# A change to a kernel

A Trainium2 kernel in raw Bass. Each change is traced through the code before it is run; then its result is given, and at the end why.

## The inputs

From the reference program:

~~~python
D_MODEL = 1024
BATCH = 1
SEQ = 256
DEPTH = 2
EPS = 1e-6
ROPE_THETA = 10000.0
D_FF = 2816
CONV_K = 4
BLOCK = 128
D_MIX = 2 * D_MODEL
SSD_WIDTH = D_MIX // 2
SSD_HEAD_DIM = 64
SSD_HEADS = SSD_WIDTH // SSD_HEAD_DIM
SSD_GROUPS = 2
SSD_STATE = 128
SSD_CONV_DIM = SSD_WIDTH + 2 * SSD_GROUPS * SSD_STATE
SSD_CHUNK = 128
ML_WIDTH = D_MIX - SSD_WIDTH
ML_HEADS = 4
ML_V_DIM = ML_WIDTH // ML_HEADS
ML_QK_DIM = ML_V_DIM // 2
ML_CHUNK = 128
HY_SPLITS = (SSD_WIDTH, SSD_CONV_DIM, SSD_HEADS, ML_HEADS * ML_QK_DIM, ML_HEADS * ML_QK_DIM,
             ML_WIDTH, ML_WIDTH, ML_HEADS, ML_HEADS)
HY_IN = sum(HY_SPLITS)
ATT_HEAD_DIM = 64
ATT_HEADS = D_MODEL // ATT_HEAD_DIM
IDX_HEADS = ATT_HEADS // 2
IDX_DIM = ATT_HEAD_DIM
TOPK_MAX = 256
SA_SPLITS = (ATT_HEADS * ATT_HEAD_DIM, ATT_HEAD_DIM, ATT_HEAD_DIM, IDX_HEADS * IDX_DIM, IDX_DIM, IDX_HEADS)
SA_IN = sum(SA_SPLITS)
N_EVEN = (DEPTH + 1) // 2
N_ODD = DEPTH // 2
GRID_W = 64
NA_HEADS = 8
NA_HEAD_DIM = 64
def setup_inputs(seed=0):
    out = dict(first_inputs(seed))
    for name, value in second_inputs(seed + 1).items():
        if name != "x":
            out[name + "_2"] = value
    return out
def setup_inputs(seed=0):
    import zlib
    import numpy as np
    out = dict(_drawn_inputs(seed))
    spreads = {}
    factors = {'hy_conv_b': 2.89,
     'hy_d_skip': 3.611,
     'hy_igate_bias': 64.0,
     'hy_mlstm_norm': 3.438,
     'sa_q_norm': 8.0,
     'sa_k_norm': 8.0,
     'na_q_norm_2': 8.0,
     'na_k_norm_2': 8.0,
     'na_rpb_2': 5.971,
     'gla_gf_up_2': 2.669,
     'gla_gf_bias_2': 22.546,
     'gla_gb_bias_2': 43.04,
     'gla_out_norm_2': 3.886,
     'mla_cq_norm_2': 8.0,
     'mla_ckv_norm_2': 8.0,
     'mla_q_norm_2': 8.0,
     'mla_k_norm_2': 8.0,
     'ffn2_norm_2': 2.696,
     'gla_gb_up_2': 8.0}
    for name, (base, spread) in spreads.items():
        noise = np.random.default_rng([zlib.crc32(name.encode()), seed]).standard_normal(out[name].shape)
        drawn = base * np.exp(spread * noise) if base else spread * noise
        out[name] = __import__('jax').numpy.asarray(drawn.astype(out[name].dtype))
    for name, factor in factors.items():
        out[name] = (out[name] * factor).astype(out[name].dtype)
    return out
~~~

## The kernel

This version passes the check below. Parts that the changes do not touch are left out, as marked.

~~~python
from contextlib import ExitStack
import concourse.bass as bass
import numpy as np
from concourse import mybir
F32 = mybir.dt.float32
F32R = mybir.dt.float32r
BF16 = mybir.dt.bfloat16
I32 = mybir.dt.int32
ALU = mybir.AluOpType
ACT = mybir.ActivationFunctionType
AX = mybir.AxisListType
P = 128
S = 256
TT = S // P
D = 1024
KD = D // P
FF = 2816
DEPTH = 2
EPS = 1e-6
NEG = -1e30
TAKEN_KEY = -3e38
# ... lines 22 to 25 left out
COLS = 256
# ... lines 27 to 34 left out
ML_H = 4
# ... lines 36 to 46 left out
SA_H, SA_IH, SA_D = 16, 8, 64
SA_IN = SA_H * SA_D + 2 * SA_D + SA_IH * SA_D + SA_D + SA_IH
SA_K, SA_V, SA_QI = 1024, 1088, 1152
SA_KI, SA_WI = SA_QI + SA_IH * SA_D, SA_QI + SA_IH * SA_D + SA_D
SA_TILES = (4, 5, 6, 0, 1, 2, 3)
SA_W = [min(COLS, SA_IN - i * COLS) for i in SA_TILES]
SA_ROW = P + S
# ... lines 54 to 59 left out
MLA_H, MLA_NOPE, MLA_R, MLA_DV = 4, 128, 64, 128
# ... lines 61 to 68 left out
G_CW, G_CB, G_SSD, G_ML, G_GLA, G_CQ, G_CKV = 96, 144, 156, 164, 172, 174, 178
# ... lines 70 to 75 left out
C_ID, C_CAUS_T, C_INV = 0, 128, 256
# ... lines 77 to 86 left out
def constants():
# ... lines 88 to 99 left out
    for at, m in ((C_LE, i <= j), (C_GT, i > j), (C_GE, i >= j), (C_LT, i < j)):
        c[:, at:at + P] = same & m
    half = MLA_R // 2
# ... lines 103 to 111 left out
        self.at = {}
    def __call__(self, sem, n=1):
        self.at[sem.name] = self.at.get(sem.name, 0) + n
# ... lines 115 to 117 left out
        self.next, self.uses, self.filled = 0, [0] * 4, [0] * 4
    def take(self, by_piece=False):
        b = self.next
        self.next = (b + 1) % 4
        self.uses[b] += 1
        self.filled[b] += not by_piece
        return b
class Thread:
    def __init__(self, e, step):
        self.e, self.step = e, step
        self.see, self.banks, self.piece = Tally(), Banks(), 0
    def link(self, ins):
        ins.then_inc(self.step, 1)
        self.e.wait_ge(self.step, self.see(self.step))
    def done(self, ins, sem):
        ins.then_inc(sem, 1)
        self.e.wait_ge(sem, self.see(sem))
def two_blocks(nc, A, out):
    with ExitStack() as ctx:
        def sb(name, shape, dt=F32, where=ctx):
            return where.enter_context(nc.sbuf_tensor(name, shape, dt))
        def sem(name):
            return ctx.enter_context(nc.semaphore(name))
        xT = sb("xT", [P, KD, S])
        hT = sb("hT", [P, 2, KD, S], F32R)
# ... lines 143 to 146 left out
        parts = (part_hi, part_lo)
# ... lines 148 to 154 left out
        gated_room = ctx.enter_context(nc.sbuf_tensor("gated_room", [P, 2048], F32))
# ... lines 156 to 165 left out
        squares = sb("squares", [P, 2048])
# ... lines 167 to 173 left out
        stat = sb("stat", [P, 4, 32])
# ... lines 175 to 177 left out
        acc = ctx.enter_context(nc.psum_tensor("acc", [P, 4, 512], F32))
        bank = ctx.enter_context(nc.psum_tensor("bank", [P, 4, 512], F32))
# ... lines 180 to 186 left out
        ctx.enter_context(nc.sbuf_tensor("later_room", [P, TT * SSD_W + ML_H * S], F32))
# ... lines 188 to 219 left out
        with ExitStack() as m:
# ... lines 221 to 224 left out
            with ExitStack() as g:
                sa = sb("sa", [P, TT, SA_IN], where=g)
                sa_kd = sb("sa_kd", [P, TT, 2, P], where=g)
                sa_qT = sb("sa_qT", [P, 8, S], where=g)
                sa_kT = sb("sa_kT", [P, 1, S], where=g)
                sa_qiT = sb("sa_qiT", [P, 4, S], where=g)
                sa_kiT = sb("sa_kiT", [P, 1, S], where=g)
                sa_sc = sb("sa_sc", [P, SA_ROW], where=g)
                sa_m8 = sb("sa_m8", [P, TT, 8], where=g)
                sa_bias = sb("sa_bias", [P, SA_ROW], F32R, where=g)
                sa_ident = sb("sa_ident", [P, P], F32R, where=g)
                sa_index = sb("sa_index", [P, SA_IH, SA_ROW], where=g)
# ... lines 237 to 243 stand in the diff
            z = sb("z", [P, TT, Z_IN], where=m)
            mix = sb("mix", [P, TT, D], where=m)
            gt = sb("gt", [P, TT, D], where=m)
# ... lines 247 to 274 left out
            a_in = squares[:, 1024:2048].rearrange("p (h a n) -> p h a n", h=GLA_H, a=TT)
# ... lines 276 to 282 left out
        x_in = [sem(f"x_in{i}") for i in range(2)]
        sa_score, sa_max, sa_exp, sa_norm = sem("sa_score_full"), sem("sa_max_ready"), sem("sa_exp_ready"), sem("sa_norm_ready")
        sa_flip, sa_flipped, sa_value = sem("sa_flip_full"), sem("sa_flipped"), sem("sa_value_full")
# ... lines 286 to 291 stand in the diff
            sem("na_flip_full"), sem("na_flipped"), sem("na_value_full"), sem("na_out_hi"), sem("na_out_lo"))
        na_src, mla_src, c_squares, c_roots = sem("na_src"), sem("mla_src"), sem("c_squares"), sem("c_roots")
        gl_in, gl_log, gl_decays = sem("gl_in"), sem("gl_log"), sem("gl_decays")
# ... lines 295 to 317 left out
        norm_src, squares_ready = sem("norm_src"), sem("squares_ready")
        flip_src = sem("flip_src")
# ... lines 320 to 324 left out
        ident = const[:, C_ID:C_ID + P]
# ... lines 326 to 344 left out
        def claim(t, by_piece=False):
# ... lines 346 to 370 left out
        def split_hi(t, n, i=None):
            if n < len(PIECES):
                size = PIECES[n]
                t.e.wait_ge(raw_in[n % SLOTS], later(16 * (n // SLOTS + 1), i, 16 * LOOP // SLOTS))
                t.e.activation(part_hi[:, n % SLOTS, 0:size], raw[:, n % SLOTS, 0:size], ACT.Copy).then_inc(hi_ready, 1)
        def split_lo(t, n, i=None):
            if n < len(PIECES):
                size = PIECES[n]
                t.e.wait_ge(hi_ready, later(n + 1, i, LOOP))
                t.e.tensor_tensor(part_lo[:, n % SLOTS, 0:size], raw[:, n % SLOTS, 0:size],
                                  part_hi[:, n % SLOTS, 0:size].bitcast(F32), ALU.subtract).then_inc(lo_ready, 1)
        def next_hi(t):
            t.piece += 1
            split_hi(t, t.piece - 1 + LEAD)
# ... lines 385 to 456 left out
        def down_tile(pe, rows_hl, moving, d, first, last):
            for g, w in PASSES:
                mm = pe.matmul(acc[:, d // 2, (d % 2) * S:(d % 2 + 1) * S], rows_hl(w)[:, d * P:(d + 1) * P], moving(g),
                               start=(first and d % 2 == 0 and g + w == 0), stop=(last and g == 1),
                               skip_group_check=True)
            return mm
        def ffn_down(pe, c, s, first=False, last=False):
# ... lines 464 to 667 left out
        def root_vector(t, total, d, last_factor=False):
            dve = t.e
            o, n = total.offset % 32, total.shape[-1]
            v, y, w = (stat[:, j, o:o + n] for j in (1, 2, 3))
            t.link(dve.tensor_scalar(v, total, 1.0 / d, EPS, ALU.mult, ALU.add))
            t.link(dve.tensor_scalar(y.bitcast(I32), v.bitcast(I32), -0.5, float(0x5f3759df), ALU.mult, ALU.add))
            def weight():
                if n == 1:
                    t.link(dve.scalar_tensor_tensor(w, y, y, v, ALU.mult, ALU.mult))
                else:
                    t.link(dve.tensor_tensor(w, y, y, ALU.mult))
                    t.link(dve.tensor_tensor(w, w, v, ALU.mult))
            weight()
            t.link(dve.scalar_tensor_tensor(total, w, 0.375, w, ALU.mult, ALU.mult))
            t.link(dve.scalar_tensor_tensor(total, w, -1.25, total, ALU.mult, ALU.add))
            t.link(dve.scalar_tensor_tensor(y, total, 1.875, y, ALU.add, ALU.mult))
            weight()
            t.link(dve.tensor_scalar(w, w, -0.5, 1.5, ALU.mult, ALU.add))
            if last_factor:
                return y, w
            t.link(dve.tensor_tensor(y, y, w, ALU.mult))
            return y
# ... lines 690 to 711 left out
        def flip_tensor(t, src, n, rows_out=P, order=None):
            pe, out = t.e, []
            pe.wait_ge(flip_src, t.see(flip_src))
            for k0 in range(0, n, 2):
                b = claim(t)
                out.append((taken[b], t.banks.uses[b]))
                for k in range(k0, min(k0 + 2, n)):
                    for a in range(TT):
                        o = (k - k0) * S + a * P
                        mm = pe.transpose(bank[0:rows_out, b, o:o + P], src(k, a), ident if order is None else order)
                mm.then_inc(full[b], 1)
            return out
# ... lines 724 to 742 left out
        def flip_scalar(t, dst, n, scale=None, rows_out=P):
# ... lines 744 to 754 left out
        def flip_vector(t, dst, n, scale=None, rows_out=P):
# ... lines 756 to 759 left out
        def split_flip_scalar(t, dst, n, scale=None):
# ... lines 761 to 768 left out
        def split_flip_vector(t, dst, n, scale=None, signal=True):
# ... lines 770 to 782 left out
        def project_tensor(t, widths, feature_major=False, h_waits=None, root=False):
            pe = t.e
            for i, w in enumerate(widths):
                s = arrived(t)
                b = claim(t, by_piece=True)
                for a in range(2):
                    def product(k, p, q, first, last):
                        if feature_major:
                            return pe.matmul(bank[:, b, a * S:(a + 1) * S], slot_cols(s, q)[:, k, a * P:(a + 1) * P],
                                             hT[:, p, k, :], start=first, stop=last)
                        return pe.matmul(bank[:, b, a * COLS:a * COLS + w], hT[:, p, k, a * P:(a + 1) * P],
                                         slot_cols(s, q, w)[:, k, :], start=first, stop=last)
                    if h_waits and a == 0:
                        for ks, low in ((range(0, 6), False), (range(0, 4), True), (range(6, KD), False), (range(4, KD), True)):
                            for k in ks:
                                h_waits[low](k)
                                if low:
                                    mm = product(k, 1, 0, False, k == KD - 1)
                                else:
                                    product(k, 0, 0, k == 0, False)
                                    product(k, 0, 1, False, False)
                    else:
                        for k in range(KD):
                            for p, q in PASSES:
                                mm = product(k, p, q, k == 0 and p + q == 0, k == KD - 1 and p == 1)
                    if root and i == 1 and a == 0:
                        root_col_tensor(t)
                mm.then_inc(piece_done, 1)
                if root and i == 1:
                    root_row_tensor(t)
                h_waits = None
# ... lines 814 to 830 left out
        def project_rows_vector(t, dsts, scale=1.0):
# ... lines 832 to 880 left out
        def out_piece(t, actT, k0, first=False, last=False):
# ... lines 882 to 892 left out
            def evicted(b):
                return taken[b], t.banks.uses[b]
# ... lines 895 to 1028 left out
            def values(c, heads):
                for h in heads:
                    b = claim(t)
                    mm = pe.matmul(bank[:, b, 0:ML_VA], ml_decay[:, h // 2, h % 2 * S + c * P:h % 2 * S + (c + 1) * P],
                                   mv[:, c, h, :], start=True, stop=(c == 0))
                    if c:
                        mm = pe.matmul(bank[:, b, 0:ML_VA], qw[:, h, :], cst[:, h, :], start=False, stop=True)
                    mm.then_inc(full[b], 1)
# ... lines 1037 to 1075 left out
        def hybrid_scalar(t):
# ... lines 1077 to 1168 left out
            def values(c, heads):
                for h in heads:
                    b = filled(t)
                    act.activation(hm[:, c, h, :], bank[:, b, 0:ML_VA], ACT.Copy)
                    if c:
                        act.wait_ge(*squared[h])
                    squared.append((taken[b], t.banks.uses[b]))
                    act.activation(junk[:, h, :], bank[:, b, 0:ML_V], ACT.Square,
                                   accum_out=stat[:, 0, 8 + c * ML_H + h:9 + c * ML_H + h]).then_inc(taken[b], 1)
            def squares_of(g):
                act.wait_ge(hy_gated, g + 1)
                for a in range(TT):
                    ins = act.activation(zg[:, a, g * 512:(g + 1) * 512], xs[:, a, g * 512:(g + 1) * 512], ACT.Square,
                                         accum_out=stat[:, 0, 2 * a + g:2 * a + g + 1])
                ins.then_inc(hy_squares, 1)
# ... lines 1184 to 1207 left out
        def hybrid_vector(t):
            dve = t.e
            r = lambda n, k=SSD_H: hrow[0:k, n, :]
            def evicted(b):
                return taken[b], t.banks.uses[b]
# ... lines 1213 to 1232 left out
            first = []
# ... lines 1234 to 1303 left out
            def take():
                b = t.banks.take()
                return evicted(b)
# ... lines 1307 to 1371 left out
            dve.tensor_tensor(kw[:, :, :], bank_of(b).rearrange("p (h n) -> p h n", h=ML_H),
                              cols[:, 0, 56:60].unsqueeze(2).to_broadcast([P, ML_H, P]), ALU.mult).then_inc(taken[b], 1)
# ... lines 1374 to 1398 left out
            dve.sem_inc(hy_roots, 1)
# ... lines 1400 to 1438 left out
        SA_PARTS = ((0, 0, P), (1, P, S))
        def index_tensor(t, h0):
            pe, made = t.e, []
            for h in range(h0, h0 + 4):
                b = claim(t)
                r = 64 * (h % 2)
                for a, o, n in SA_PARTS:
# ... lines 1446 to 1450 left out
        def out_rows_tensor(t, k0):
            pe = t.e
            s = arrived(t)
            for d in range(KD):
                for k in (k0, k0 + 1):
# ... lines 1456 to 1464 stand in the diff
        def out_rows_tail(t):
            pe = t.e
            s = arrived(t)
# ... lines 1468 to 1474 stand in the diff
            mm.then_inc(piece_done, 1)
        def sparse_tensor(t):
            pe = t.e
            all_taken(t)
            project_tensor(t, SA_W[0:4], h_waits=hT_waits(t), root=True)
            index_in = flip_tensor(t, lambda k, a: sa[:, a, SA_QI + k * P:SA_QI + (k + 1) * P], 4)
            index_in += flip_tensor(t, lambda k, a: sa_kd[:, a, 1, :], 1)
            project_tensor(t, SA_W[4:5])
# ... lines 1483 to 1487 left out
            pe.matmul(acc[:, 2, 0:SA_ROW], sa_ident[:, :], sa_bias[:, :], start=True, stop=False, skip_group_check=True)
            pe.wait_ge(sa_diag_made, 1)
            for h in range(SA_IH):
                pe.wait_ge(*made[h])
                for a, o, n in SA_PARTS:
# ... lines 1493 to 1560 stand in the diff
                r = 64 * (h % 2)
                return lambda part: dst[r:r + 64, part, h // 2, :], r, 64
            return at
        def head_views(ap, at, heads, d=64):
            v = ap[:, :, at:at + heads * d].rearrange("p a (h d) -> p a h d", d=d)
            return v
        def index_scalar(t, h0):
            for h in range(h0, h0 + 4):
                b = filled(t)
                t.e.activation(sa_index[:, h, :], bank[:, b, 0:SA_ROW], ACT.Relu,
                               scale=float(SA_IH) ** -0.5 * float(SA_D) ** -0.5).then_inc(taken[b], 1)
        def flip_scaled_scalar(t, dst, n, scale=1.0):
            for k0 in range(0, n, 2):
                m = min(2, n - k0)
                b = filled(t)
                t.e.activation(dst[:, k0:k0 + m, :], bank[:, b, 0:m * S].rearrange("p (k s) -> p k s", s=S), ACT.Copy,
                               scale=scale).then_inc(taken[b], 1)
        def head_root(h):
            return stat[:, 2, 16 * (h // 8):16 * (h // 8) + 16].rearrange("p (a n) -> p n a", a=TT)[:, h % 8, :]
        def sparse_scalar(t):
            act = t.e
            tiles = [sa[:, :, i * COLS:i * COLS + w] for i, w in zip(SA_TILES, SA_W)]
# ... lines 1583 to 1591 left out
            def squares_of(tile, at):
                return act.activation(squares[:, 0:1024].rearrange("p (a n d) -> p a n d", a=TT, d=64)[:, :, at:at + 4, :],
                                      tile.rearrange("p a (n d) -> p a n d", d=64), ACT.Square)
# ... lines 1595 to 1606 left out
            act.activation(squares[:, 1024:1024 + TT * 64].rearrange("p (a d) -> p a d", a=TT), sa[:, :, SA_K:SA_K + 64],
                           ACT.Square).then_inc(squares_ready, 1)
            diagonals(0)
            first = out_of(3)
            flip_scaled_scalar(t, sa_qiT, 4)
            flip_scaled_scalar(t, sa_kiT, 1)
            diagonals(1).then_inc(sa_diag_made, 1)
            act.wait_ge(*first)
            squares_of(tiles[3], 0)
            next_hi(t)
            second = out_of(4)
            act.wait_ge(*second)
            squares_of(tiles[4], 4).then_inc(squares_ready, 1)
# ... lines 1620 to 1663 stand in the diff
            n0 = t.piece
# ... lines 1665 to 1676 stand in the diff
            def joined(v, heads):
                tmp = temps(heads)
                dve.tensor_tensor(v[:, :, :, 0:32], tmp[0], tmp[1], ALU.subtract)
                t.link(dve.tensor_tensor(v[:, :, :, 32:64], tmp[2], tmp[3], ALU.add))
            plain = (cos, sin, sin, cos)
            gained = [sa_rope[:, n, :, :] for n in range(4)]
# ... lines 1683 to 1685 left out
            dve.tensor_scalar(sa_ident[:, :], ident, NEG, None, ALU.mult)
            for a, o, n in SA_PARTS:
# ... lines 1688 to 1700 left out
            dve.sem_inc(flip_src, 2)
            dve.wait_ge(squares_ready, t.see(squares_ready))
            t.link(dve.tensor_reduce(stat[:, 0, 16:18], squares[:, 1024:1024 + TT * 64].rearrange("p (a d) -> p a d", a=TT),
                                     AX.X, ALU.add))
            y = root_vector(t, stat[:, 0, 16:18], 64)
            v = head_views(sa, SA_K, 1)
            k_rows = sa[:, :, SA_K:SA_K + 64]
            t.link(dve.tensor_tensor(k_rows, k_rows, y.unsqueeze(2).to_broadcast([P, TT, 64]), ALU.mult))
            t.link(dve.tensor_tensor(v, v, rows[:, R_SAK:R_SAK + 64].unsqueeze(1).unsqueeze(1)
                                     .to_broadcast([P, TT, 1, 64]), ALU.mult))
            turn(v, 1, plain)
            joined(v, 1)
            for n in range(2):
# ... lines 1714 to 1720 stand in the diff
            next_lo(t)
            next_lo(t)
            for _ in range(3):
                t.banks.take()
            b = t.banks.take(by_piece=True)
            dve.wait_ge(taken[b], t.banks.uses[b])
            turn(first, 8, gained, some=slice(4, 8))
# ... lines 1728 to 1744 stand in the diff
                for a, o, n in SA_PARTS:
                    ins = dve.max(sa_m8[:, a, :], rest[:, o:o + n])
# ... lines 1747 to 1793 stand in the diff
                for i in tiles:
                    load_cols(t, A["w_in_2"][l], i * COLS, min(COLS, Z_IN - i * COLS))
            def load_gates(n):
# ... lines 1797 to 1815 left out
        def evicted(t, b):
            return taken[b], t.banks.uses[b]
# ... lines 1818 to 1869 left out
        def combine(t, n):
# ... lines 1871 to 1880 left out
            dve.sem_inc(acc_taken, 4)
            t.see(acc_taken, 4)
            dve.sem_inc(gt_free, 1)
        def combine_half(t, n):
# ... lines 1885 to 1897 left out
            dve.sem_inc(acc_taken, 2)
            t.see(acc_taken, 2)
        def na_tensor(t, l):
            pe = t.e
            base = NA_H * l
            lo = lambda h: 64 * (h % 2)
# ... lines 1904 to 1923 left out
            for i in range(NA_H + 3):
# ... lines 1925 to 1945 left out
                if h >= 0:
# ... lines 1947 to 1950 left out
                    for st in range(TT):
                        mm = pe.matmul(acc[r:r + 64, 3, 0:S], z[:, st, Z_NV + h * 64:Z_NV + (h + 1) * 64],
                                       soft_pT[:, h % 2, st * S:(st + 1) * S], start=(st == 0), stop=(st == TT - 1),
                                       skip_group_check=True)
# ... lines 1955 to 1959 left out
        def na_scalar(t, l):
# ... lines 1961 to 1982 left out
            def exponential(i):
                act.wait_ge(na_max, base + i + 1)
                for a in range(TT):
                    ins = act.activation(soft[:, i % 3, a, :], soft[:, i % 3, a, :], ACT.Exp,
                                         bias=soft_m[:, i % 2, 0, a:a + 1], accum_out=soft_m[:, i % 2, 1, a:a + 1])
# ... lines 1988 to 2448 left out
        def c_gain(l, k):
            at = (G_CQ if k < 2 else G_CKV) + 2 * l + k % 2
            return gain[:, at:at + 1]
        def triple_vector(t, l):
# ... lines 2453 to 2470 left out
            tables = [gt[:, n, 512:768].rearrange("p (n a c) -> p n a c", n=4, a=TT) for n in range(2)]
            cos = late(C_COS, 64).rearrange("p (a c) -> p a c", a=TT)
            sin = late(C_SIN, 64).rearrange("p (a c) -> p a c", a=TT)
            for at, table in zip((R_MQ, R_MK), tables):
                lo, hi = (rows[:, at + P + n:at + P + n + 32].unsqueeze(1).to_broadcast([P, TT, 32]) for n in (0, 32))
# ... lines 2476 to 2500 left out
            def turn(lo, hi, table, out_lo, out_hi, tmp):
                for n, v in enumerate((lo, hi, lo, hi)):
                    ins = dve.tensor_tensor(tmp[n], v, table(n), ALU.mult)
                t.link(ins)
                dve.tensor_tensor(out_lo, tmp[0], tmp[1], ALU.subtract)
                t.link(dve.tensor_tensor(out_hi, tmp[2], tmp[3], ALU.add))
# ... lines 2507 to 2604 left out
        def _(sp):
# ... lines 2606 to 2619 left out
        at = 0
# ... lines 2621 to 2625 left out
        at = 0
# ... lines 2627 to 2655 left out
        def _(act):
            t = Thread(act, steps["act"])
            act.dma_start(ident, A["constants"][:, 0:P]).then_inc(first_in, 16)
            act.dma_start(*first_gain).then_inc(first_in, 16)
            for half in range(2):
                c = slice(half * 512, (half + 1) * 512)
                act.dma_start(x_tok[:, :, c], A["x"][0].rearrange("(a p) d -> p a d", p=P)[:, :, c]).then_inc(x_in[half], 16)
            b = filled(t)
            act.activation(gain[:, 0:N_GF], bank[:, b, 0:N_GF], ACT.Copy).then_inc(taken[b], 1)
            act.wait_ge(taken[b], t.banks.uses[b])
            for b in range(4):
                act.wait_ge(x_ready, t.see(x_ready))
                for k in (2 * b, 2 * b + 1):
                    act.activation(hT[:, 0, k, :], xT[:, k, :], ACT.Copy, scale=gain[:, k:k + 1]).then_inc(hT_hi, 1)
# ... lines 2670 to 2672 left out
            act.activation(squares[:, :], xT[:, :, :].rearrange("p k s -> p (k s)"), ACT.Square).then_inc(x_squares, 1)
# ... lines 2674 to 2682 left out
            for c in range(4):
                b = filled(t)
                act.activation(x_tok[:, :, c * S:(c + 1) * S], halves(b), ACT.Copy).then_inc(x_token, 1)
        @block.gpsimd
        def _(pool):
# ... lines 2688 to 2699 left out
            def layer_rows(l):
                for at, n, v in ((R_GB, 256, A["gla_gf_bias_2"]), (R_GB + 256, 256, A["gla_gb_bias_2"]),
                                 (R_MQ, 192, A["mla_q_norm_2"]), (R_MK, 192, A["mla_k_norm_2"])):
                    pool.dma_start(rows[:, at:at + n], v[l].partition_broadcast(P)).then_inc(later_in, 16)
                for d, v in enumerate((A["gla_gf_up_2"], A["gla_gb_up_2"])):
                    pool.dma_start(gate_up[:, d, :], v[l]).then_inc(later_in, 16)
            layer_rows(0)
# ... lines 2707 to 2712 stand in the diff
                if l:
                    layer_rows(l)
                rpb = A["na_rpb_2"]
                for a in range(TT):
                    for half in range(2):
                        for r in range(ROWS):
                            row = r - (2 * a + half) + WIN_R - 1
# ... lines 2720 to 2723 left out
                            pool.wait_ge(piece_done, pieces_through(l + 1) + 5 + (2 * a + half) * ROWS + r)
# ... lines 2725 to 2730 left out
                pool.sem_inc(bias_ready, 1)
        @block.vector
        def _(dve):
# ... lines 2734 to 2747 left out
            for k in range(KD):
                if k % 2 == 0:
                    dve.wait_ge(hT_hi, t.see(hT_hi, 2))
                dve.scalar_tensor_tensor(hT[:, 1, k, :], xT[:, k, :], gain[:, k:k + 1], hT[:, 0, k, :].bitcast(F32),
                                         ALU.mult, ALU.subtract).then_inc(hT_ready, 1)
# ... lines 2753 to 2755 left out
            for n in range(4):
# ... lines 2757 to 2763 left out
                if n in (1, 2):
                    dve.sem_inc(bias_room, 1)
# ... lines 2766 to 2770 left out
        def _(pe):
            t = Thread(pe, steps["pe"])
            t.acc_uses = t.roots = 0
            pe.sem_inc(piece_done, SLOTS)
# ... lines 2775 to 2821 left out
~~~

## The check

Each version is built for the chip and then run in the instruction-level simulator with its race detector on. The run must end, and the outputs must be finite and agree with the reference within bounds. A version can fail by a data race, a semaphore race, a deadlock, NaN or inf, wrong values, a read of memory that it has not written, or a refusal by the build. The simulator fills memory that was never written with NaN and refuses most reads of bytes that still belong to an earlier tile.

## Change 1, to the kernel above

~~~diff
--- before.py
+++ after.py
@@ -237,7 +237,7 @@
                 sa_rope = sb("sa_rope", [P, 4, TT, 32], where=g)
                 sa_prob = sb("sa_prob", [P, 3, SA_ROW], where=g)
                 sa_pT = sb("sa_pT", [P, 2, SA_ROW], where=g)
-                sa_m = sb("sa_m", [P, 2, 2, TT], where=g)
+                sa_m = sb("sa_m", [P, 4, 2, TT], where=g)
                 sa_r = sb("sa_r", [P, 2, TT], where=g)
                 sa_rt = sb("sa_rt", [P, 4 * TT * (SA_IH + 1) * 32], where=g)
                 sa_diag = sb("sa_diag", [P, TT, SA_IH, P], where=g)
@@ -286,6 +286,8 @@
         sa_out_hi, sa_out_lo = sem("sa_out_hi"), sem("sa_out_lo")
         sa_mask, sa_diag_made, sa_summed = sem("sa_mask_ready"), sem("sa_diag_made"), sem("sa_index_summed")
         sa_late_full, sa_late_taken = sem("sa_late_query_full"), sem("sa_late_query_taken")
+        sa_late_squares, sa_late_turned = sem("sa_late_squares"), sem("sa_late_query_turned")
+        sa_mean, sa_root = sem("sa_mean_square_ready"), sem("sa_root_ready")
         na_score, na_biased, na_max, na_exp, na_norm = (
             sem("na_score_full"), sem("na_biased"), sem("na_max_ready"), sem("na_exp_ready"), sem("na_norm_ready"))
         na_flip, na_flipped, na_value, na_hi, na_lo = (
@@ -1456,9 +1458,9 @@
                     mm = down_tile(pe, lambda w: slot_rows(s, w)[:, k - k0, :], lambda g: hT[:, g, k, :], d, k == 0,
                                    k == KD - 1)
             mm.then_inc(piece_done, 1)
-        OUT_STEPS = (8, 12, 16)
-        HI_STEPS = (8, 8, 12, 16)
-        LOW_STEPS = (7, 8, 8, 12, 12)
+        OUT_STEPS = (4, 6, 8)
+        HI_STEPS = (4, 4, 6, 8)
+        LOW_STEPS = (3, 4, 4, 6, 6)
         def head_banks(t, to_come=0):
             b = (t.banks.next + to_come - 1) % 4
             return ((b + 1) % 4, (b + 2) % 4), (b + 3) % 4, b
@@ -1468,7 +1470,7 @@
             order = [(d, k) for k in (6, 7) for d in range(4)] + [(d, k) for d in range(4, KD) for k in (6, 7)]
             for d, k in order:
                 if k == 7 and d == 0:
-                    pe.wait_ge(sa_out_lo, SA_H)
+                    pe.wait_ge(sa_out_lo, SA_H // 2)
                 mm = down_tile(pe, lambda w: slot_rows(s, w)[:, k - 6, :], lambda g: hT[:, g, k, :], d, False, k == KD - 1)
                 if k == 7 and d in (1, 3, 5):
                     mm.then_inc(acc_full, 1)
@@ -1493,68 +1495,77 @@
                     mm = pe.matmul(acc[:, 2, o:o + n], sa_diag[:, a, h, :], sa_index[:, h, o:o + n],
                                    start=False, stop=(h == SA_IH - 1), skip_group_check=True)
             mm.then_inc(sa_summed, 1)
-            project_tensor(t, SA_W[5:6])
             heads_in_flips = flip_tensor(t, lambda k, a: sa_kd[:, a, 0, :], 1)
             heads_in_flips += flip_tensor(t, lambda k, a: sa[:, a, k * P:(k + 1) * P], 2)
-            project_tensor(t, SA_W[6:7])
+            project_tensor(t, SA_W[5:6])
             for evicted_at in heads_in_flips:
                 pe.wait_ge(*evicted_at)
-            pe.wait_ge(sa_mask, 1)
-            last_piece = evicted(t, (t.banks.next - 1) % 4)
             lo = lambda h: 64 * (h % 2)
-            score_banks, flip_bank, value_bank = head_banks(t, 1)
-            for i in range(SA_H + 3):
-                if i < SA_H:
-                    if i > 1:
-                        pe.wait_ge(sa_exp, i - 1)
-                    if i == SA_H // 2:
+            def scores(j):
+                for a, o, n in SA_PARTS:
+                    for i in (2 * j, 2 * j + 1):
+                        mm = pe.matmul(score_rows(i)[:, o:o + n], sa_qT[lo(i):lo(i) + 64, j, a * P:(a + 1) * P],
+                                       sa_kT[lo(i):lo(i) + 64, 0, 0:n], start=True, stop=True)
+                mm.then_inc(sa_score, 1)
+            def flips(h):
+                pe.wait_ge(sa_norm, h + 1)
+                if h:
+                    pe.wait_ge(sa_flipped, h)
+                for o in (0, P, 2 * P):
+                    mm = pe.transpose(bank[:, flip_bank, o:o + P], sa_prob[:, h % 3, o:o + P], ident)
+                mm.then_inc(sa_flip, 1)
+            def values(h):
+                pe.wait_ge(sa_flipped, h + 1)
+                if h > 1:
+                    pe.wait_ge(sa_out_lo, h // 2)
+                r = lo(h)
+                pe.matmul(bank[r:r + 64, value_bank, 0:S], sa[:, 0, SA_V:SA_V + SA_D], sa_pT[:, h % 2, 0:S],
+                          start=True, stop=False, skip_group_check=True)
+                pe.matmul(bank[r:r + 64, value_bank, P:S], sa[:, 1, SA_V:SA_V + SA_D], sa_pT[:, h % 2, S:SA_ROW],
+                          start=False, stop=True, skip_group_check=True).then_inc(sa_value, 1)
+            score_banks, flip_bank, value_bank = head_banks(t, 2)
+            score_rows = lambda i: acc[:, 2 + i, :] if i < 2 else bank[:, score_banks[i % 2], :]
+            pe.wait_ge(sa_max, 0 + 1)
+            scores(0)
+            project_tensor(t, SA_W[6:7])
+            last_piece = evicted(t, flip_bank)
+            for j in range(1, SA_H // 2 + 2):
+                if j < SA_H // 2:
+                    if j > 1:
+                        pe.wait_ge(sa_max, 1 + 2 * j)
+                    if j == 2:
+                        pe.wait_ge(*second_flips[0])
+                    if j == SA_H // 4:
                         pe.wait_ge(sa_late_taken, 1)
-                    if i == 4:
-                        pe.wait_ge(*second_flips[0])
-                    b = score_banks[i % 2]
-                    pe.matmul(bank[:, b, 0:SA_ROW], sa_ident[:, :], sa_bias[:, :], start=True, stop=False,
-                              skip_group_check=True)
-                    for a, o, n in SA_PARTS:
-                        mm = pe.matmul(bank[:, b, o:o + n], sa_qT[lo(i):lo(i) + 64, i // 2, a * P:(a + 1) * P],
-                                       sa_kT[lo(i):lo(i) + 64, 0, 0:n], start=False, stop=True, skip_group_check=True)
-                    mm.then_inc(sa_score, 1)
-                if i == 1:
-                    second_flips = flip_tensor(t, lambda k, a: sa[:, a, (k + 2) * P:(k + 3) * P], 2)
-                if i == 2:
-                    pe.wait_ge(*last_piece)
-                if i == SA_H // 2 - 1:
-                    pe.wait_ge(flip_src, t.see(flip_src))
+                    scores(j)
+                if j == SA_H // 4 - 1:
+                    pe.wait_ge(sa_late_turned, 1)
                     for k in range(4):
                         for a in range(TT):
                             o = (k % 2) * S + a * P
                             mm = pe.transpose(acc[:, k // 2, o:o + P], sa[:, a, (k + 4) * P:(k + 5) * P], ident)
                     mm.then_inc(sa_late_full, 1)
-                if i in OUT_STEPS:
-                    if i == OUT_STEPS[0]:
+                if j in OUT_STEPS[0:2]:
+                    if j == OUT_STEPS[0]:
                         acc_is_free(t)
-                    pe.wait_ge(sa_out_lo, i - 4)
-                    out_rows_tensor(t, 2 * OUT_STEPS.index(i))
-                h = i - 2
-                if 0 <= h < SA_H:
-                    pe.wait_ge(sa_norm, h + 1)
-                    if h:
-                        pe.wait_ge(sa_flipped, h)
-                    for n, o in enumerate((0, P, 2 * P)):
-                        mm = pe.transpose(bank[:, flip_bank, o:o + P], sa_prob[:, h % 3, o:o + P], ident)
-                    mm.then_inc(sa_flip, 1)
-                h = i - 3
-                if h >= 0:
-                    pe.wait_ge(sa_flipped, h + 1)
-                    if h == 0:
-                        pe.wait_ge(*second_flips[0])
-                    if h > 1:
-                        pe.wait_ge(sa_out_lo, h - 1)
-                    r = lo(h)
-                    pe.matmul(bank[r:r + 64, value_bank, 0:S], sa[:, 0, SA_V:SA_V + SA_D], sa_pT[:, h % 2, 0:S],
-                              start=True, stop=False, skip_group_check=True)
-                    pe.matmul(bank[r:r + 64, value_bank, P:S], sa[:, 1, SA_V:SA_V + SA_D], sa_pT[:, h % 2, S:SA_ROW],
-                              start=False, stop=True, skip_group_check=True).then_inc(sa_value, 1)
-            pe.wait_ge(sa_out_lo, SA_H - 2)
+                    pe.wait_ge(sa_out_lo, j - 2)
+                    out_rows_tensor(t, 2 * OUT_STEPS.index(j))
+                if j > 1:
+                    values(2 * j - 4)
+                if j == 1:
+                    pe.wait_ge(*last_piece)
+                if j <= SA_H // 2:
+                    flips(2 * j - 2)
+                if j == 1:
+                    second_flips = flip_tensor(t, lambda k, a: sa[:, a, (k + 2) * P:(k + 3) * P], 2)
+                if j > 1:
+                    values(2 * j - 3)
+                if j <= SA_H // 2:
+                    flips(2 * j - 1)
+                if j == OUT_STEPS[2]:
+                    pe.wait_ge(sa_out_lo, j - 2)
+                    out_rows_tensor(t, 2 * OUT_STEPS.index(j))
+            pe.wait_ge(sa_out_lo, SA_H // 2 - 1)
             out_rows_tail(t)
         def pair_of(dst):
             def at(h):
@@ -1620,44 +1631,58 @@
             index_scalar(t, 0)
             index_scalar(t, 4)
             next_hi(t)
-            act.activation(gated_room[:, 0:1], ident[:, 0:1], ACT.Exp)
+            act.activation(gated_room[:, 0:1], ident[:, 0:1], ACT.Ln, bias=1.0)
+            def root_of(half):
+                v, w = stat[:, 1, 16 * half:16 * half + 16], stat[:, 3, 16 * half:16 * half + 16]
+                act.wait_ge(sa_mean, half + 1)
+                t.link(act.activation(w, v, ACT.Ln))
+                t.link(act.activation(v, w, ACT.Exp, scale=-0.5))
+                act.activation(stat[:, 2, 16 * half:16 * half + 16], v, ACT.Copy, scale=-1.0).then_inc(sa_root, 1)
+            flip_scaled_scalar(t, sa_kT, 1)
+            flip_scaled_scalar(t, sa_qT[:, 0:2, :], 2, float(SA_D) ** -0.5)
+            root_of(0)
+            next_hi(t)
             third = out_of(5)
             act.wait_ge(*third)
-            act.wait_ge(norm_src, t.see(norm_src))
-            squares_of(tiles[5], 0)
-            flip_scaled_scalar(t, sa_kT, 1)
-            flip_scaled_scalar(t, sa_qT[:, 0:2, :], 2, float(SA_D) ** -0.5)
+            squares_of(tiles[5], 0).then_inc(sa_late_squares, 1)
+            score_banks, flip_bank, value_bank = head_banks(t, 2)
+            def exp_of(i):
+                act.wait_ge(sa_max, 2 + i)
+                for a, o, n in SA_PARTS:
+                    ins = act.activation(sa_prob[:, i % 3, o:o + n], sa_index[:, i % 4, o:o + n], ACT.Exp, scale=-1.0,
+                                         bias=sa_m[:, i % 4, 0, a:a + 1], accum_out=sa_m[:, i % 4, 1, a:a + 1])
+                ins.then_inc(sa_exp, 1)
+            def flipped(h):
+                act.wait_ge(sa_flip, h + 1)
+                act.activation(sa_pT[:, h % 2, :], bank[:, flip_bank, 0:SA_ROW], ACT.Copy).then_inc(sa_flipped, 1)
             next_hi(t)
+            exp_of(0)
             last = out_of(6)
+            exp_of(1)
             act.wait_ge(*last)
-            squares_of(tiles[6], 4).then_inc(squares_ready, 1)
-            t.see(squares_ready, 3)
-            score_banks, flip_bank, value_bank = head_banks(t, 1)
-            for i in range(SA_H + 3):
-                if i < SA_H:
-                    act.wait_ge(sa_max, i + 1)
-                    for a, o, n in SA_PARTS:
-                        ins = act.activation(sa_prob[:, i % 3, o:o + n], bank[:, score_banks[i % 2], o:o + n], ACT.Exp,
-                                             bias=sa_m[:, i % 2, 0, a:a + 1], scale=head_root(i)[:, a:a + 1],
-                                             accum_out=sa_m[:, i % 2, 1, a:a + 1])
-                    ins.then_inc(sa_exp, 1)
-                if i == 1:
+            squares_of(tiles[6], 4).then_inc(sa_late_squares, 1)
+            for j in range(1, SA_H // 2 + 2):
+                if j <= SA_H // 2:
+                    flipped(2 * j - 2)
+                if j == 1:
                     flip_scaled_scalar(t, sa_qT[:, 2:4, :], 2, float(SA_D) ** -0.5)
-                if i == SA_H // 2 - 1:
+                if j == 2:
+                    root_of(1)
+                if j < SA_H // 2:
+                    exp_of(2 * j)
+                if j == SA_H // 4 - 1:
                     act.wait_ge(sa_late_full, 1)
                     act.activation(sa_qT[:, 4:8, :].rearrange("p (b k) s -> p b (k s)", b=2), acc[:, 0:2, :], ACT.Copy,
                                    scale=float(SA_D) ** -0.5).then_inc(sa_late_taken, 1)
-                for _ in range(HI_STEPS.count(i)):
+                if j > 1:
+                    act.wait_ge(sa_value, 2 * j - 2)
+                    act.activation(hT[:, 0, j - 2, :], bank[:, value_bank, 0:S], ACT.Copy).then_inc(sa_out_hi, 1)
+                if j <= SA_H // 2:
+                    flipped(2 * j - 1)
+                if j < SA_H // 2:
+                    exp_of(2 * j + 1)
+                for _ in range(HI_STEPS.count(j)):
                     next_hi(t)
-                h = i - 2
-                if 0 <= h < SA_H:
-                    act.wait_ge(sa_flip, h + 1)
-                    act.activation(sa_pT[:, h % 2, :], bank[:, flip_bank, 0:SA_ROW], ACT.Copy).then_inc(sa_flipped, 1)
-                h = i - 3
-                if h >= 0:
-                    act.wait_ge(sa_value, h + 1)
-                    r = 64 * (h % 2)
-                    act.activation(hT[r:r + 64, 0, h // 2, :], bank[r:r + 64, value_bank, 0:S], ACT.Copy).then_inc(sa_out_hi, 1)
         def sparse_vector(t):
             dve = t.e
             cos, sin = rope1[:, 0, :, :], rope1[:, 1, :, :]
@@ -1665,12 +1690,12 @@
             def temps(heads):
                 return [sa_rt[:, n * TT * heads * 32:(n + 1) * TT * heads * 32]
                         .rearrange("p (a h c) -> p a h c", a=TT, h=heads) for n in range(4)]
-            def turn(v, heads, tables, parts=(0, 1, 2, 3), some=None):
+            def turn(v, heads, tables, some=None):
                 some = some or slice(0, heads)
                 n_some = some.stop - some.start
                 tmp = [x[:, :, some, :] for x in temps(heads)]
                 lo, hi = v[:, :, some, 0:32], v[:, :, some, 32:64]
-                for n in parts:
+                for n in range(4):
                     ins = dve.tensor_tensor(tmp[n], (lo, hi)[n % 2], tables[n].unsqueeze(2).to_broadcast([P, TT, n_some, 32]),
                                             ALU.mult)
                 t.link(ins)
@@ -1714,7 +1739,7 @@
                 ins = dve.tensor_copy(sa_kd[:, :, 0, n * 64:(n + 1) * 64], k_rows)
             t.link(ins)
             dve.sem_inc(flip_src, 1)
-            first, second = head_views(sa, 0, 8), head_views(sa, 512, 8)
+            first = head_views(sa, 0, 8)
             b = t.banks.take(by_piece=True)
             dve.wait_ge(taken[b], t.banks.uses[b])
             turn(first, 8, gained, some=slice(0, 4))
@@ -1728,17 +1753,21 @@
             dve.wait_ge(squares_ready, t.see(squares_ready))
             joined(first, 8)
             dve.sem_inc(flip_src, 2)
+            def mean_of(half):
+                dve.tensor_scalar(stat[:, 1, 16 * half:16 * half + 16], stat[:, 0, 16 * half:16 * half + 16], 1.0 / SA_D, EPS,
+                                  ALU.mult, ALU.add).then_inc(sa_mean, 1)
             t.link(dve.tensor_reduce(stat[:, 0, 0:16], squares[:, 0:1024].rearrange("p (n d) -> p n d", n=16), AX.X, ALU.add))
             dve.sem_inc(norm_src, 1)
-            root_vector(t, stat[:, 0, 0:16], 64)
+            mean_of(0)
             for _ in range(4 + 4):
                 t.banks.take()
-            t.banks.take(by_piece=True)
             for _ in range(2):
                 t.banks.take()
             t.banks.take(by_piece=True)
+            score_banks, flip_bank, value_bank = head_banks(t, 2)
+            score_rows = lambda i: acc[:, 2 + i, :] if i < 2 else bank[:, score_banks[i % 2], :]
+            t.banks.take(by_piece=True)
             t.banks.take()
-            score_banks, flip_bank, value_bank = head_banks(t)
             dve.wait_ge(sa_summed, 1)
             for turn_n in range(TOPK // 8):
                 rest = acc[:, 2, :] if turn_n == 0 else sa_sc
@@ -1747,47 +1776,57 @@
                 t.link(ins)
                 for a, o, n in SA_PARTS:
                     ins = dve.match_replace(sa_sc[:, o:o + n], sa_m8[:, a, :], rest[:, o:o + n], TAKEN_KEY)
+                if turn_n:
+                    t.link(ins)
+                else:
+                    t.done(ins, sa_max)
+            for a, o, n in SA_PARTS:
+                ins = dve.scalar_tensor_tensor(sa_sc[:, o:o + n], sa_sc[:, o:o + n], 0.5 * TAKEN_KEY,
+                                               sa_bias[:, o:o + n].bitcast(F32), ALU.is_gt, ALU.max)
+            t.link(ins)
+            t.link(dve.tensor_scalar(sa_sc[:, :], sa_sc[:, :], NEG, None, ALU.mult))
+            dve.wait_ge(sa_root, 1)
+            def masked(i):
+                dve.wait_ge(sa_score, i // 2 + 1)
+                for a, o, n in SA_PARTS:
+                    ins = dve.tensor_tensor_reduce(sa_index[:, i % 4, o:o + n], score_rows(i)[:, o:o + n], sa_sc[:, o:o + n],
+                                                   head_root(i)[:, a:a + 1], -NEG, ALU.add, ALU.min, sa_m[:, i % 4, 0, a:a + 1])
+                ins.then_inc(sa_max, 1)
+            def normed(h):
+                dve.wait_ge(sa_exp, h + 1)
+                t.link(dve.reciprocal(sa_r[:, h % 2, :], sa_m[:, h % 4, 1, :]))
+                for a, o, n in SA_PARTS:
+                    ins = dve.tensor_scalar(sa_prob[:, h % 3, o:o + n], sa_prob[:, h % 3, o:o + n],
+                                            sa_r[:, h % 2, a:a + 1], None, ALU.mult)
+                ins.then_inc(sa_norm, 1)
+            def late_sums(at):
+                dve.wait_ge(sa_late_squares, at // 4 + 1)
+                ins = dve.tensor_reduce(stat[:, 0, 16:32].rearrange("p (a n) -> p a n", a=TT)[:, :, at:at + 4],
+                                        squares[:, 0:1024].rearrange("p (a n d) -> p a n d", a=TT, d=64)[:, :, at:at + 4, :],
+                                        AX.X, ALU.add)
                 t.link(ins)
-            for a, o, n in SA_PARTS:
-                ins = dve.scalar_tensor_tensor(sa_bias[:, o:o + n], sa_sc[:, o:o + n], 0.5 * TAKEN_KEY,
-                                               sa_bias[:, o:o + n].bitcast(F32), ALU.is_gt, ALU.max)
-            ins.then_inc(sa_mask, 1)
-            for i in range(SA_H + 3):
-                if i < SA_H:
-                    dve.wait_ge(sa_score, i + 1)
-                    for a, o, n in SA_PARTS:
-                        ins = dve.tensor_reduce(sa_m[:, i % 2, 0, a:a + 1], bank[:, score_banks[i % 2], o:o + n], AX.X,
-                                                ALU.max, negate=True)
-                    t.link(ins)
-                    dve.tensor_tensor(sa_m[:, i % 2, 0, :], sa_m[:, i % 2, 0, :], head_root(i), ALU.mult).then_inc(sa_max, 1)
-                h = i - 1
-                if 0 <= h < SA_H:
-                    dve.wait_ge(sa_exp, h + 1)
-                    t.link(dve.reciprocal(sa_r[:, h % 2, :], sa_m[:, h % 2, 1, :]))
-                    for a, o, n in SA_PARTS:
-                        ins = dve.tensor_scalar(sa_prob[:, h % 3, o:o + n], sa_prob[:, h % 3, o:o + n],
-                                                sa_r[:, h % 2, a:a + 1], None, ALU.mult)
-                    ins.then_inc(sa_norm, 1)
-                if i == 2:
-                    dve.wait_ge(squares_ready, t.see(squares_ready))
-                    t.link(dve.tensor_reduce(stat[:, 0, 16:32], squares[:, 0:1024].rearrange("p (n d) -> p n d", n=16), AX.X,
-                                             ALU.add))
-                if i == 3:
-                    root_vector(t, stat[:, 0, 16:32], 64)
-                if i in (4, 5):
-                    turn(second, 8, gained, ((0, 1), (2, 3))[i - 4])
-                if i == 6:
-                    joined(second, 8)
-                    dve.sem_inc(flip_src, 1)
+            for j in range(SA_H // 2 + 2):
+                if j == SA_H // 4:
+                    dve.wait_ge(sa_root, 2)
+                if j < SA_H // 2:
+                    masked(2 * j)
+                if 1 <= j <= SA_H // 2:
+                    normed(2 * j - 1)
+                if j < SA_H // 2:
+                    masked(2 * j + 1)
+                if j < 2:
+                    late_sums(4 * j)
+                if j == 1:
+                    mean_of(1)
+                if j > 1:
+                    dve.wait_ge(sa_out_hi, j - 1)
+                    dve.tensor_tensor(hT[:, 1, j - 2, :], bank[:, value_bank, 0:S], hT[:, 0, j - 2, :].bitcast(F32),
+                                      ALU.subtract).then_inc(sa_out_lo, 1)
+                if j < SA_H // 2:
+                    normed(2 * j)
                 for n, step in enumerate(LOW_STEPS):
-                    if step == i:
+                    if step == j:
                         split_lo(t, n0 + 7 + n)
-                h = i - 3
-                if h >= 0:
-                    dve.wait_ge(sa_out_hi, h + 1)
-                    r = 64 * (h % 2)
-                    dve.tensor_tensor(hT[r:r + 64, 1, h // 2, :], bank[r:r + 64, value_bank, 0:S],
-                                      hT[r:r + 64, 0, h // 2, :].bitcast(F32), ALU.subtract).then_inc(sa_out_lo, 1)
             t.piece = n0 + 9
         def triple_sync(t, l):
             def load_z(tiles):
@@ -2707,6 +2746,16 @@
             pool.wait_ge(later_in, later_loaded(0))
             def pieces_through(n):
                 return SLOTS + sum(len(FFN_PIECES) + len(m) for m in MIXER_PIECES[:n + 1]) + n * len(FFN_PIECES)
+            second = head_views(sa, 512, 8)
+            halves_of = (second[:, :, :, 0:32], second[:, :, :, 32:64])
+            turned = [sa_rt[:, n * 512:(n + 1) * 512].rearrange("p (a h c) -> p a h c", a=TT, h=8) for n in range(4)]
+            pool.wait_ge(sa_late_squares, 2)
+            for n in range(4):
+                ins = pool.tensor_tensor(turned[n], halves_of[n % 2],
+                                         sa_rope[:, n, :, :].unsqueeze(2).to_broadcast([P, TT, 8, 32]), ALU.mult)
+            t.link(ins)
+            pool.tensor_tensor(halves_of[0], turned[0], turned[1], ALU.subtract)
+            t.done(pool.tensor_tensor(halves_of[1], turned[2], turned[3], ALU.add), sa_late_turned)
             win = late(C_WIN, GRID_W)
             for l in range(DEPTH):
                 pool.wait_ge(bias_room, l + 1)
~~~

### Trace

1. Hunks in order.
   - `sa_m` grows from 2 to 4 slots.
   - Semaphores `sa_late_squares`, `sa_late_turned`, `sa_mean`, `sa_root` are new.
   - `OUT_STEPS`, `HI_STEPS`, `LOW_STEPS` are halved for head pairs. The tail waits for `SA_H // 2`.
   - PE: the flips of k and q now precede project 5. `scores(0)` goes to acc banks 2 and 3 before project 6. `scores(j)` for j≥1 goes to the two score banks. The mask matmul is gone.
   - ACT: root by Ln/Exp, a moved flip block, one additional `next_hi`, and exp from `sa_index` into `sa_prob`.
   - DVE: the mask is built in `sa_sc`, and `tensor_tensor_reduce` reads scores from PSUM and writes `sa_index` and `sa_m`.
   - Pool: the second half of the rotary turn through `sa_rt`.

2. Space. `sa_m` gains 2·2·2·4 = 32 bytes per partition, which is negligible.

3. Does `scores(0)` overwrite acc bank 2 while the top-k reads it? Turn 0 ends in `t.done(ins, sa_max)`, so `sa_max` is 1 once `max` and `match_replace` have read `acc[:, 2, :]`. PE does `pe.wait_ge(sa_max, 0 + 1)`. Later turns read `sa_sc`. That closes it.

4. `sa_max` counts. `masked(i)` raises it to 2+i and `exp_of(i)` waits for 2+i. `scores(j)` for j>1 waits for 1+2j, which means `masked(2j-1)` is done. At j=2 that is 5, so heads 2 and 3 have been read; at j=7 it is 15, head 13. The counts agree.

5. Row tiles. `scores(j)` alternates heads at rows 0–63 and 64–127. Even heads go to one bank and odd heads to the other, so two row tiles never share a bank. The Trainium skill's PSUM page makes that sharing a collision; here it is avoided. Each product has `start=True` and nothing accumulates across the parts, so the cleared bits do no harm.

6. Bank map. Let N be `t.banks.next` on PE after project 5. The claims just before are: k flip N-3, q flip N-2 (one bank for n=2), project 5 at N-1. `head_banks(t, 2)` gives b = N+1. So the score banks are N+2 and N+3, the flip bank is N and the value bank is N+1. Project 6 then claims N and the second flips claim N+1. DVE takes 2, then one by piece, then calls `head_banks(t, 2)`, so it gets the same map. ACT calls it after `out_of(5)`, again the same.

7. Who frees each bank before its first use in the loop?
   - N (flip): `last_piece = evicted(t, flip_bank)` is waited at j=1 before `flips(0)`. Closed.
   - N+1 (value): the k flip is waited through `heads_in_flips`, and the second flips through `second_flips[0]` at j=2 before `values(0)`. Closed.
   - N+2 (`score_banks[0]`): this is the q flip, in `heads_in_flips`. Closed.
   - N+3 (`score_banks[1]`): N+3 mod 4 is N-1, the bank of project 5. Its reader is ACT's `third = out_of(5)`. This one stays open.

8. Following N+3. `score_rows(3)` is `bank[:, score_banks[1], :]`, written by `scores(1)` with o=0, n=128 and o=128, n=256. At j=1 the guards before it are `if j > 1`, `if j == 2` and `if j == SA_H // 4` (4); none fires. Since project 5, PE has waited for `heads_in_flips`, `sa_max >= 1`, and whatever `arrived` and `claim` ask for project 6.

9. Does one of those imply `out_of(5)`? On ACT the two flip evictions precede `root_of(0)`, `next_hi` and `out_of(5)`, so their counts do not cover it. `sa_max` = 1 comes from DVE after `sa_summed`, whose chain ends at the index evictions, also earlier on ACT. Project 6's claim concerns bank N, last used by an index head. The wait on `last_piece` comes after `scores(1)`.

10. Could `arrived` for project 6 order it through the hi split? `LOW_STEPS` begins with piece n0+7, so DVE splits n0+6 by `next_lo`, and the last printed `next_lo` stands before `mean_of(0)`. ACT's `out_of(5)` stands after `root_of(0)`, which waits for `sa_mean`. The lo part of project 6 is therefore ready before ACT can reach `out_of(5)`. No order follows. The bodies of `claim` and `arrived` are left out, but by their uses they concern one bank and one piece.

11. The removed order. Before the change, project 5 preceded the head flips, and with `head_banks(t, 1)` its bank was the one the second flips claimed, hence waited for. Project 6's bank had `last_piece`. The new claim order puts project 5's bank among the score banks and no wait moved with it. PE's matmul write and ACT's read of bank N+3 are unordered.

12. Other places, briefly.
   - `sa_index` slot 0 is rewritten by `masked(4)` after `normed(0)` waited for `sa_exp` 1. `sa_summed` covers PE's earlier reads.
   - `sa_prob` slot 0 is rewritten by `exp_of(3)` after `flipped(1)`, later than flip 0.
   - Pool writes `sa_rt` after `sa_late_squares` 2. ACT reached that after `sa_mean` 1, which DVE gave after `joined(first, 8)` with its linked reduce, so it is ordered. Its operands are all in SBUF, which Pool may use.
   - `values(h)` waits for `sa_out_lo >= h // 2`. ACT waits for `sa_value` 2j-2 before reading both halves. Sound.
   - acc banks 0 and 1: `sa_late_taken` is waited at j=4 before the output rows. Sound.

13. The additional `next_hi` makes ACT split one piece further ahead (10 or more in place of one fewer). Can ACT block on a raw piece whose slot PE frees only later? That needs `SLOTS`, which is left out, so a deadlock is possible but not shown.

14. Weighing. The race on project 5's bank follows from printed lines on every schedule, since no semaphore connects the two accesses, and it is met at the first trip of the loop. A stall through the split lead would come at j=4 or later and rests on an unseen constant. The forecast is a data race on PSUM between `scores(1)` and the eviction of project 5.

Verdict before the run: it fails with a data race (chance of passing: 15 in 100).

### Result

The version failed with a data race.

~~~text
PsumBankConflict: PSUM bank conflict (core 0): PE WRITE(bank) and the earlier Activation READ(bank) both use PSUM bank 7, partitions 0-31, and nothing orders them: the earlier instruction is Activation instruction #417 and engine PE is only synchronized with Activation instructions through #411.
Prior Instruction I-2000 : ACT Activation out=[dt.float32@sa_set+2248:[[3472, 128], [1, 256]]] in=[dt.float32@bank_set+1792:[[2048, 128], [1, 256]], 0, dt.float32@root_col_set+1:[[2, 128], [1, 1]], 0] func=ActivationFunctionType.Copy  update:S[bank_taken3]++1
Current Instruction I-12770 :  PE Matmult out=[dt.float32@bank_set+1536:[[2048, 128], [1, 128]]] in=[dt.float32@sa_kT_set+16384:[[256, 64], [1, 128]], dt.float32@sa_qT_set+131328:[[2048, 64], [1, 128]]] start_tensor_calc=True stop_tensor_calc=True tile_size=(64, 128) tile_position=(64, 0) 
~~~

## Trying a fix

Steps 7, 8 and 11 found it: Activation #417 is `out_of(5)` reading bank 7, `score_banks[1]`; the PE write at offset 1536 is head 3 in `scores(1)`. PE needs that bank's `taken` count. ACT's deleted `norm_src` and `squares_ready` tallies likely matter later; restore them too.

~~~diff
--- before.py
+++ after.py
@@ -1530,4 +1530,5 @@
             project_tensor(t, SA_W[6:7])
             last_piece = evicted(t, flip_bank)
+            pe.wait_ge(*evicted(t, score_banks[1]))
             for j in range(1, SA_H // 2 + 2):
                 if j < SA_H // 2:
@@ -1662,4 +1663,6 @@
             act.wait_ge(*last)
             squares_of(tiles[6], 4).then_inc(sa_late_squares, 1)
+            t.see(norm_src)
+            t.see(squares_ready, 2)
             for j in range(1, SA_H // 2 + 2):
                 if j <= SA_H // 2:
~~~

Project 6 claims only `flip_bank`, so the use count of `score_banks[1]` is still project 5's, and its eviction now precedes `scores(1)`. ACT evicts it before needing anything from `scores(1)`, so no cycle arises. The tallies match one `norm_src` increment and two of `squares_ready`. The remaining risk is the additional `next_hi` against the unseen `SLOTS`, and later code that the first stop hid. Chance of passing: 72 in 100.

The patched version deadlocked.

~~~text
DeadlockException: Deadlock detected!
simulate(): machine quiescent with 53 timeline(s) still parked — deadlock:
  core 0 I-15253: parked on DeviceAcquire { device: Engine { engine: PE, component: WAIT_STAGE }, role: OTHER, parts: DeviceParts { mask: 65535, mode: 0 } }
  core 0 I-15253: parked on SemWait { wait: SyncWait { sync_type: semaphore, id: 113, ant_name: Some("bank_taken2"), wait_mode: sem_ge_imm, wait_value: Some(24), wait_reg: None }, receive_overhead_ns: 29 }
  core 0 I-15254: parked on DeviceAcquire { device: Engine { engine: PE, component: WAIT_STAGE }, role: OTHER, parts: DeviceParts { mask: 65535, mode: 0 } }
  core 0 I-15255: parked on DeviceAcquire { device: Engine { engine: PE, component: WAIT_STAGE }, role: OTHER, parts: DeviceParts { mask: 65535, mode: 0 } }
[cut]
~~~

### A second try, on top of the first

The PSUM conflict is gone, and a fault it hid now shows. PE is parked on `bank_taken2` at 24. In the attention only the q flip uses bank 2 by claim, and PE passed that eviction before `scores(1)`; the wait is therefore likely after it. The message is cut before any line for Activation. Recounted, ACT keeps both older printed `next_hi` calls around `out_of(5)` and four from `HI_STEPS`, but the change adds one after `root_of(0)`. DVE still splits five pieces and ends at `n0 + 9`, so ACT's `t.piece` leaves one too high. Likely ACT then waits for a raw piece whose slot needs PE, while PE needs ACT's eviction. The total must return to its former value; dropping the added call keeps the halved steps aligned.

~~~diff
--- before.py
+++ after.py
@@ -1643,5 +1643,4 @@
             flip_scaled_scalar(t, sa_qT[:, 0:2, :], 2, float(SA_D) ** -0.5)
             root_of(0)
-            next_hi(t)
             third = out_of(5)
             act.wait_ge(*third)
~~~

ACT leaves the attention with its former piece count. `HI_STEPS` and `LOW_STEPS` are halved alike, and DVE's splits at steps 4 and 6 follow the masks and norms ACT needs before its own splits, so the later `hi_ready` closes no cycle. The bank wait and tallies stay. The risk is that the cut message hides another cause, or that a further fault follows in left-out code. Chance of passing: 77 in 100.

The patched version passed the check.

The pass bears out both cures together: the bank wait orders PE after project 5's eviction, and the deadlock is gone without the added `next_hi`, given up with its earlier split. Not run on a chip. No run tested the tallies alone. That ACT's wait on `raw_in` for a split ahead needs PE's later work is a guess at left-out lines. "only the q flip uses bank 2" is false: projection, query-index flip and index-head claims use it too. All of those are evicted before the added call on ACT, so the parked wait still belongs to a claim after the attention.

## Why change 1 failed

Two engines on one PSUM bank and quadrant must be ordered; the message and the Trainium skill's PSUM page say so. Before the change, project 5's bank became the value bank, which the second `flip_tensor` claimed first, so its eviction was waited for.

On a chip the version could give wrong results: the page reports an error and mostly wrong data for a colliding read. The named pair touches different columns, but the head's next score part writes columns 128 to 383, and the eviction also reads some of them. If it came first, it would replace projection values.

The second fault likely breaks a rule of its own: a split ahead may wait only for input that can arrive without this engine's later work. The runs show a deadlock with the additional `next_hi` and none without it; which wait closed the cycle is not printed. The former count kept this order.

The trace in hindsight. The forecast of a data race was right. Steps 6 to 9 decided it: project 5 at N-1 equals N+3, `score_banks[1]`, with no wait before `scores(1)`.

Step 13 was right to fear a deadlock from the additional `next_hi`: from the index heads on, 7 printed calls (three plus four in `HI_STEPS`) stand against 6 before. The race hid it; the patched version has six calls again. Its "10 or more" rests on earlier calls, some possibly left out, and `SLOTS` and `LEAD` are left out too, so the exact cycle stays unproven.

Step 14 rightly ranked the race first. Step 10 rested partly on unprinted `next_lo` calls, and step 9 on the unseen bodies of `claim` and `arrived`; the message's synchronization count settles that neither gave an order.

To carry over. When projections and flips that rotate through PSUM banks are reordered, recompute which claim last used each bank held directly afterwards, and find what orders that claim's eviction before the first direct write. Recount the calls that work ahead too: one more can turn into a deadlock that the first fault hides.
